# Layer 0 parameter rows and SGU matrices turned by VectorE block transposes and DRAM block moves instead of TensorE, with bank 6's user list and the order of the A projection adjusted

A Trainium2 kernel in raw Bass, reviewed for correctness before it was run.

## The reference

~~~python
import jax, jax.numpy as jnp
from jax import lax
import numpy as np
D_MODEL = 1024
BATCH = 1
SEQ = 256
DEPTH = 2
POOL_GROUPS = 4
POOL_GROUP_DIM = 64
POOL_WINDOWS = (2, 4, 8, 16)
POOL_DIM = POOL_GROUPS * POOL_GROUP_DIM
ATT_HEADS = 8
HEAD_DIM = 64
ATT_DIM = ATT_HEADS * HEAD_DIM
MOBA_BLOCK = 256
MOBA_TOPK = 3
MOBA_Q_CHUNK = 64
ROPE_THETA = 10000.0
SGU_GROUPS = 4
SGU_GROUP_DIM = 64
SGU_DIM = SGU_GROUPS * SGU_GROUP_DIM
SGU_CHUNK = 128
CONV_DIM = 256
CONV_WIDTH = 31
N_BRANCH = 4
FF_DIM = -(-8 * D_MODEL // (3 * 256)) * 256
IN_DIM = POOL_DIM + 3 * ATT_DIM + 2 * SGU_DIM + 2 * CONV_DIM
EPS = 1e-6
NEG = -1e30
kernel_name = 'hybrid_pool_moba_sgu_conv_gated_block'
def rms_norm(x, g):
    xf = x.astype(jnp.float32)
    y = xf * lax.rsqrt(jnp.mean(xf * xf, axis=-1, keepdims=True) + EPS)
    return (y * g.astype(jnp.float32)).astype(x.dtype)
def layer_norm(x, g, b):
    xf = x.astype(jnp.float32)
    mu = jnp.mean(xf, axis=-1, keepdims=True)
    var = jnp.mean(jnp.square(xf - mu), axis=-1, keepdims=True)
    y = (xf - mu) * lax.rsqrt(var + EPS)
    return (y * g.astype(jnp.float32) + b.astype(jnp.float32)).astype(x.dtype)
def rope(x, positions):
    half = HEAD_DIM // 2
    inv_freq = 1.0 / (ROPE_THETA ** (jnp.arange(half, dtype=jnp.float32) / half))
    ang = positions.astype(jnp.float32)[..., None] * inv_freq
    cos = jnp.cos(ang)[:, :, None, :]
    sin = jnp.sin(ang)[:, :, None, :]
    xf = x.astype(jnp.float32)
    x1, x2 = xf[..., :half], xf[..., half:]
    out = jnp.concatenate([x1 * cos - x2 * sin, x2 * cos + x1 * sin], axis=-1)
    return out.astype(x.dtype)
def pool_mixer(xa, pool_w, pool_scale):
    B, S, _ = xa.shape
    xf = xa.astype(jnp.float32).reshape(B, S, POOL_GROUPS, POOL_GROUP_DIM)
    cs = jnp.cumsum(xf, axis=1)
    t = jnp.arange(S)
    outs = []
    for g, w in enumerate(POOL_WINDOWS):
        c = cs[:, :, g]
        lagged = jnp.pad(c, ((0, 0), (w, 0), (0, 0)))[:, :S]
        cnt = jnp.minimum(t + 1, w).astype(jnp.float32)[None, :, None]
        outs.append((c - lagged) / cnt - xf[:, :, g])
    pooled = jnp.stack(outs, axis=2)
    mixed = jnp.einsum('bsgc,gcd->bsgd', pooled, pool_w.astype(jnp.float32))
    return (mixed.reshape(B, S, POOL_DIM) * pool_scale.astype(jnp.float32)).astype(xa.dtype)
def moba_attention(q, k, v):
    B, S, H, Dh = q.shape
    s_pad = -(-S // MOBA_BLOCK) * MOBA_BLOCK
    pad = ((0, 0), (0, s_pad - S), (0, 0), (0, 0))
    q, k, v = jnp.pad(q, pad), jnp.pad(k, pad), jnp.pad(v, pad)
    nb = s_pad // MOBA_BLOCK
    nq = s_pad // MOBA_Q_CHUNK
    top = min(MOBA_TOPK, nb)
    scale = HEAD_DIM ** -0.5
    kb = k.transpose(0, 2, 1, 3).reshape(B, H, nb, MOBA_BLOCK, Dh)
    vb = v.transpose(0, 2, 1, 3).reshape(B, H, nb, MOBA_BLOCK, Dh)
    kmean = jnp.mean(kb.astype(jnp.float32), axis=3)
    q_chunks = q.transpose(0, 2, 1, 3).reshape(B, H, nq, MOBA_Q_CHUNK, Dh).transpose(2, 0, 1, 3, 4)
    b_idx = jnp.arange(B)[:, None, None, None]
    h_idx = jnp.arange(H)[None, :, None, None]
    blk_ids = jnp.arange(nb)
    key_off = jnp.arange(MOBA_BLOCK)
    q_off = jnp.arange(MOBA_Q_CHUNK)
    def one_chunk(args):
        c, qc = args
        qf = qc.astype(jnp.float32)
        blk = (c * MOBA_Q_CHUNK) // MOBA_BLOCK
        gate = jnp.einsum('bhqd,bhnd->bhqn', qf, kmean)
        gate = jnp.where(blk_ids < blk, gate, NEG)
        _, sel = lax.top_k(gate, top)
        sel_valid = sel < blk
        ks = kb[b_idx, h_idx, sel].astype(jnp.float32)
        vs = vb[b_idx, h_idx, sel].astype(jnp.float32)
        s_sel = jnp.einsum('bhqd,bhqnkd->bhqnk', qf, ks) * scale
        s_sel = jnp.where(sel_valid[..., None], s_sel, NEG).reshape(B, H, MOBA_Q_CHUNK, top * MOBA_BLOCK)
        k_own = lax.dynamic_index_in_dim(kb, blk, axis=2, keepdims=False).astype(jnp.float32)
        v_own = lax.dynamic_index_in_dim(vb, blk, axis=2, keepdims=False).astype(jnp.float32)
        s_own = jnp.einsum('bhqd,bhkd->bhqk', qf, k_own) * scale
        q_pos = c * MOBA_Q_CHUNK + q_off
        k_pos = blk * MOBA_BLOCK + key_off
        s_own = jnp.where(k_pos[None, :] <= q_pos[:, None], s_own, NEG)
        p = jax.nn.softmax(jnp.concatenate([s_sel, s_own], axis=-1), axis=-1)
        p_sel = p[..., :top * MOBA_BLOCK].reshape(B, H, MOBA_Q_CHUNK, top, MOBA_BLOCK)
        p_own = p[..., top * MOBA_BLOCK:]
        o = jnp.einsum('bhqnk,bhqnkd->bhqd', p_sel, vs) + jnp.einsum('bhqk,bhkd->bhqd', p_own, v_own)
        return o.astype(qc.dtype)
    out = lax.map(one_chunk, (jnp.arange(nq), q_chunks))
    out = out.transpose(1, 0, 3, 2, 4).reshape(B, s_pad, H * Dh)
    return out[:, :S]
def spatial_gating(z, norm_g, norm_b, w_s, b_s):
    B, S, _ = z.shape
    u, v = z[..., :SGU_DIM], z[..., SGU_DIM:]
    v = layer_norm(v, norm_g, norm_b)
    nc = S // SGU_CHUNK
    vc = v.astype(jnp.float32).reshape(B, nc, SGU_CHUNK, SGU_GROUPS, SGU_GROUP_DIM)
    mask = jnp.tril(jnp.ones((SGU_CHUNK, SGU_CHUNK), dtype=bool))
    ws = jnp.where(mask[None], w_s.astype(jnp.float32), 0.0)
    f = jnp.einsum('gts,bnsgc->bntgc', ws, vc) + b_s.astype(jnp.float32).T[None, None, :, :, None]
    return (u.astype(jnp.float32) * f.reshape(B, S, SGU_DIM)).astype(z.dtype)
def conv_module(xd, conv_w, conv_b, norm_g, norm_b):
    a, g = xd[..., :CONV_DIM], xd[..., CONV_DIM:]
    h = a * jax.nn.sigmoid(g)
    h = lax.conv_general_dilated(
        h, conv_w[:, None, :], window_strides=(1,), padding=[(CONV_WIDTH - 1, 0)],
        dimension_numbers=('NWC', 'WIO', 'NWC'), feature_group_count=CONV_DIM) + conv_b
    return jax.nn.silu(layer_norm(h, norm_g, norm_b))
def setup_inputs(seed: int = 0) -> dict:
    key = jax.random.key(seed)
    ks = jax.random.split(key, 32)
    L, D = DEPTH, D_MODEL
    def nrm(k, shape, scale):
        return jax.random.normal(k, shape, jnp.float32) * scale
    x = nrm(ks[0], (BATCH, SEQ, D), 1.0)
    positions = (jax.random.randint(ks[1], (BATCH, 1), 0, 1024) + jnp.arange(SEQ)[None, :]).astype(jnp.int32)
    return {
        'x': x,
        'positions': positions,
        'norm_mix_g': 1.0 + nrm(ks[2], (L, D), 0.05),
        'w_in': nrm(ks[3], (L, D, IN_DIM), D ** -0.5),
        'w_gate': nrm(ks[4], (L, D, N_BRANCH * D), D ** -0.5),
        'b_gate': nrm(ks[5], (L, N_BRANCH * D), 0.1),
        'pool_w': nrm(ks[6], (L, POOL_GROUPS, POOL_GROUP_DIM, POOL_GROUP_DIM), POOL_GROUP_DIM ** -0.5),
        'pool_scale': 1.0 + nrm(ks[7], (L, POOL_DIM), 0.1),
        'sgu_norm_g': 1.0 + nrm(ks[8], (L, SGU_DIM), 0.05),
        'sgu_norm_b': nrm(ks[9], (L, SGU_DIM), 0.02),
        'sgu_w': nrm(ks[10], (L, SGU_GROUPS, SGU_CHUNK, SGU_CHUNK), SGU_CHUNK ** -0.5),
        'sgu_b': 1.0 + nrm(ks[11], (L, SGU_GROUPS, SGU_CHUNK), 0.1),
        'conv_w': nrm(ks[12], (L, CONV_WIDTH, CONV_DIM), CONV_WIDTH ** -0.5),
        'conv_b': nrm(ks[13], (L, CONV_DIM), 0.02),
        'conv_norm_g': 1.0 + nrm(ks[14], (L, CONV_DIM), 0.05),
        'conv_norm_b': nrm(ks[15], (L, CONV_DIM), 0.02),
        'w_proj_a': nrm(ks[16], (L, POOL_DIM, D), POOL_DIM ** -0.5),
        'w_proj_b': nrm(ks[17], (L, ATT_DIM, D), ATT_DIM ** -0.5),
        'w_proj_c': nrm(ks[18], (L, SGU_DIM, D), SGU_DIM ** -0.5),
        'w_proj_d': nrm(ks[19], (L, CONV_DIM, D), CONV_DIM ** -0.5),
        'w_o': nrm(ks[20], (L, D, D), D ** -0.5),
        'norm_ffn_g': 1.0 + nrm(ks[21], (L, D), 0.05),
        'w_ffn_in': nrm(ks[22], (L, D, 2 * FF_DIM), D ** -0.5),
        'w_ffn_out': nrm(ks[23], (L, FF_DIM, D), FF_DIM ** -0.5),
        'final_norm_g': 1.0 + nrm(ks[24], (D,), 0.05),
    }
def reference(x, positions, norm_mix_g, w_in, w_gate, b_gate, pool_w, pool_scale,
              sgu_norm_g, sgu_norm_b, sgu_w, sgu_b, conv_w, conv_b, conv_norm_g, conv_norm_b,
              w_proj_a, w_proj_b, w_proj_c, w_proj_d, w_o, norm_ffn_g, w_ffn_in, w_ffn_out,
              final_norm_g):
    B, S, D = x.shape
    splits = np.cumsum([POOL_DIM, ATT_DIM, ATT_DIM, ATT_DIM, 2 * SGU_DIM]).tolist()
    for l in range(DEPTH):
        xn = rms_norm(x, norm_mix_g[l])
        proj = xn @ w_in[l]
        xa, q, k, v, zc, xd = jnp.split(proj, splits, axis=-1)
        q = rope(q.reshape(B, S, ATT_HEADS, HEAD_DIM), positions)
        k = rope(k.reshape(B, S, ATT_HEADS, HEAD_DIM), positions)
        v = v.reshape(B, S, ATT_HEADS, HEAD_DIM)
        ya = pool_mixer(xa, pool_w[l], pool_scale[l])
        yb = moba_attention(q, k, v)
        yc = spatial_gating(jax.nn.gelu(zc), sgu_norm_g[l], sgu_norm_b[l], sgu_w[l], sgu_b[l])
        yd = conv_module(xd, conv_w[l], conv_b[l], conv_norm_g[l], conv_norm_b[l])
        gates = jax.nn.sigmoid((xn @ w_gate[l] + b_gate[l]).astype(jnp.float32)).reshape(B, S, N_BRANCH, D)
        merged = (gates[:, :, 0] * (ya @ w_proj_a[l]) + gates[:, :, 1] * (yb @ w_proj_b[l])
                  + gates[:, :, 2] * (yc @ w_proj_c[l]) + gates[:, :, 3] * (yd @ w_proj_d[l]))
        x = x + merged.astype(x.dtype) @ w_o[l]
        hn = rms_norm(x, norm_ffn_g[l])
        gu = hn @ w_ffn_in[l]
        x = x + (jax.nn.silu(gu[..., :FF_DIM]) * gu[..., FF_DIM:]) @ w_ffn_out[l]
    return rms_norm(x, final_norm_g)
_drawn_inputs = setup_inputs
def setup_inputs(seed=0):
    import zlib
    import numpy as np
    out = dict(_drawn_inputs(seed))
    spreads = {}
    factors = {'sgu_norm_g': 3.877,
     'sgu_norm_b': 8.0,
     'conv_b': 3.351,
     'conv_norm_b': 6.914,
     'conv_norm_g': 3.013}
    for name, (base, spread) in spreads.items():
        noise = np.random.default_rng([zlib.crc32(name.encode()), seed]).standard_normal(out[name].shape)
        drawn = base * np.exp(spread * noise) if base else spread * noise
        out[name] = __import__('jax').numpy.asarray(drawn.astype(out[name].dtype))
    for name, factor in factors.items():
        out[name] = (out[name] * factor).astype(out[name].dtype)
    return out
~~~

## The kernel before

This version passed the check below.

Parts that the change does not touch are left out, as marked.

~~~python
from contextlib import ExitStack
import numpy as np
import concourse.bass as bass
from concourse import mybir
ALU = mybir.AluOpType
ACT = mybir.ActivationFunctionType
AX = mybir.AxisListType
F32 = mybir.dt.float32
F32R = mybir.dt.float32r
BF16 = mybir.dt.bfloat16
I32 = mybir.dt.int32
P = 128
EPS = 1e-6
NEG = -1e30
WINDOWS = (2, 4, 8, 16)
HEAD_DIM = 64
ROPE_THETA = 10000.0
PAD = 16
RING = 3
UC = 256
W_IN_UNITS = (("q", 256), ("q", 512), ("k", 768), ("k", 1024), ("sgu_v", 2048), ("glu_gate", 2560),
              ("glu_in", 2304), ("v0", 1280), ("v1", 1280), ("sgu_u", 1792), ("pool", 0))
V_BANK = (3, 0)
N_IN = len(W_IN_UNITS)
U_GATE = N_IN
GATE_BRANCH = (0, 2, 1, 3)
U_PROJ_A = U_GATE + 12
U_PROJ_C = U_PROJ_A + 1
U_PROJ_B = U_PROJ_A + 2
U_PROJ_D = U_PROJ_A + 4
U_GATE_D = U_PROJ_A + 5
U_WO = U_GATE_D + 4
U_FFN = U_WO + 4
FF_STEPS = 11
UNITS = U_FFN + 3 * FF_STEPS
USES = UNITS // RING
FF_ITERS = 4
U_LOOP = U_FFN + 2
U_TAIL = U_LOOP + 6 * FF_ITERS
J_TAIL = 1 + 2 * FF_ITERS
ORDER_A = tuple((U_PROJ_A + i) % 4 for i in range(4))
def gate_of(u):
    if U_GATE <= u < U_PROJ_A:
        i, dp = divmod(u - U_GATE, 4)
        return GATE_BRANCH[i], dp
    if U_GATE_D <= u < U_WO:
        return 3, u - U_GATE_D
    return None
LINE = 16
SLACK = 8 * LINE
def ffn_kind(u):
    if u < U_LOOP:
        return "GU"[u - U_FFN]
    return "O" if u == UNITS - 1 else "GUO"[(u - U_LOOP) % 3]
NARROW, NATURAL = (1, 7), (7, 1)
FFN_OUT = ((7, 5), (6, 6))
# ... lines 57 to 64 left out
ATT = (10, 12, 14, 17)
SCORES_AT = (10, 10, 14, 14)
SCORE_BANK = (4, 6, 4, 6)
FOLD_BANK = 0
PV_AT = 21
PV_BANK = (3, 7, 4, 6)
PT_DMAS = 4
FOLD_AT, POOL_AT, POOL_BANK = 10, 14, (1, 0)
def bank_users(b):
    if b >= 4:
        return []
    users = [(u, f"unit{u}") for u in range(U_PROJ_A) if u % 4 == b]
    users += [(PV_AT, f"PV{hp}") for hp in range(4) if PV_BANK[hp] == b]
    users += [(POOL_AT, "pool")] if b in POOL_BANK else []
    users += [(FOLD_AT, "F")] if b == FOLD_BANK else []
    return [what for _, what in sorted(users)] + ["A", "B", f"unit{U_GATE_D + b}"]
BANKS = {b: bank_users(b) for b in range(4)}
FFN_FROM = [len(BANKS[b]) for b in range(4)]
for b in range(4):
    BANKS[b] += [f"ffn{j}" for j in range(b % 2, FF_STEPS, 2)]
BANKS[4] = ["S0", "S2", "PV2", "C", "D", "stat2"]
BANKS[5] = ["S0", "S2", "cT1", "C", "D"]
BANKS[6] = ["R1", "par", "wsT", "S1", "S3", "PV3", "C", "D"]
BANKS[7] = ["stat1", "S1", "S3", "PV1", "C", "D"]
TAPS = {7: 1, 9: 1, 11: 2, 12: 1, 13: 3, 14: 1, 15: 4, 16: 3, 17: 3, 18: 4, 19: 4, 20: 4}
POOL_TAPS_FIRST = 8
CONV_BUFS = 4
ACT_TAPS = {7: 4, 8: 4, 9: 2, 10: 2, 13: 3, 14: 2, 15: 3, 16: 4, 17: 3, 18: 4}
ROWS = {"pool_scale": (0, 2), "conv_b": (2, 2), "conv_norm_g": (4, 2), "conv_norm_b": (6, 2), "conv_w": (8, 62),
        "b_gate": (70, 32)}
N_ROWS = 102
DVE_CHAIN = 141
POOL_CHAIN_PER_LAYER = 10
TAIL_LINKS = 3
LAST_ORDER = (0, 2, 1, 3)
def spread_sum(l, n):
    return (l, n) != (0, 0)
FFN_BLOCKS = [tuple(range(32 * i // 24, 32 * (i + 1) // 24)) for i in range(24)]
ROWS_OUT = ((slice(0, 512),), (slice(0, 256), slice(256, 512)))
def build(nc, T, out, inv_freq, inv_count):
    L, D, IN_DIM = T["w_in"].shape
    S = T["x"].shape[1]
    FF = T["w_ffn_out"].shape[1]
    KT = D // P
    TT = S // P
    CW = T["conv_w"].shape[1]
    HP = 4
    SCALE = float(HEAD_DIM) ** -0.5
    assert FF == FF_STEPS * UC and UNITS % RING == 0 and U_LOOP % RING == 2
    with ExitStack() as ctx:
        def sb(name, shape, dt=F32):
            return ctx.enter_context(nc.sbuf_tensor(name, shape, dt))
        def sem(name):
            return ctx.enter_context(nc.semaphore(name))
# ... lines 119 to 139 left out
        diag = trig[:, 2, :].rearrange("p (t s) -> p t s", t=TT)
        def part(owner, a, shape):
            flat = owner.rearrange("p k s -> p (k s)") if len(owner.shape) == 3 else owner
            n = int(np.prod(shape))
            return flat[:, a:a + n].rearrange("p (i j) -> p i j", j=shape[-1]) if len(shape) == 2 else flat[:, a:a + n]
        swapped = gates[:, 0:KT, :]
        swish_t, glu_t = conv_a, yd_f
        prob_blocks = [[nc.dram_tensor(f"prob_blocks{l}{hp}", [P, 6 * P], F32).ap() for hp in range(HP)] for l in range(L)]
        probs = part(sq[:, :, :], 0, [6 * P])
        turned = [part(trig[:, :, :], 0, [6 * P]), part(gates[:, 26:29, :], 0, [6 * P])]
        probsT = [part(sq[:, :, :], 6 * P, [6 * P]), part(qk[:, 0:3, :], 0, [6 * P]),
                  part(gates[:, 29:32, :], 0, [6 * P]), part(qk[:, 3:6, :], 0, [6 * P])]
        conv_n = part(sq[:, :, :], 12 * P, [TT, 256])
        conv_q = part(sq[:, :, :], 12 * P, [4 * P])
        conv_t = part(sq[:, :, :], 0, [4 * P])
        conv_turned = turned[0][:, 0:4 * P]
        conv_blocks = [nc.dram_tensor(f"conv_blocks{l}", [P, 4 * P], F32).ap() for l in range(L)]
        E = PAD + S
        g_b = gates[:, KT:2 * KT, :]
        s2, s4 = part(g_b, 0, [2, E]), part(g_b, 2 * E, [2, E])
        s8, s16 = part(g_b, 4 * E, [E]), part(g_b, E, [E])
        conv_p = gates[:, 2 * KT - 2:2 * KT, :]
        g_d = gates[:, 3 * KT:4 * KT, :]
        zv, zu = g_d[:, 0:2, :], g_d[:, 2:4, :]
        yc_f, ya_f, pooled = g_d[:, 4:6, :], g_d[:, 0:2, :], g_d[:, 6:8, :]
        mtmp = part(qk[:, :, :], 0, [2, 2 * S])
        ff_g, ff_a = (qk[:, 2 * i:2 * i + 2, :] for i in range(2))
        rows = sb("rows", [P, P])
        rows_t = sb("rows_t", [P, P])
# ... lines 169 to 195 left out
        banks = ctx.enter_context(nc.psum_tensor("bank", [P, 8, 512], F32))
# ... lines 197 to 215 left out
        table_ready = sem("table_ready")
        glu_ready = sem("glu_ready")
        gelu_done = sem("gelu_done")
        gate_ready = sem("gate_ready")
        rden_ready = sem("rden_ready")
        pj_done = sem("pj_done")
        ydp_done = sem("ydp_done")
        swish_ready = sem("swish_ready")
        silu_done = sem("silu_done")
        ffs_ready = sem("ffs_ready")
        act_hi_ready = sem("act_hi_ready")
        act_lo_ready = sem("act_lo_ready")
        par_done = sem("par_done")
        swap_in = [sem(f"swap_in{i}") for i in range(4)]
        rope_ready = sem("rope_ready")
        tri_ready = sem("tri_ready")
        wst_done = sem("wst_done")
        vn_ready = sem("vn_ready")
        f_done = sem("f_done")
        yc_ready = sem("yc_ready")
        pooled_ready = sem("pooled_ready")
        pool_done = sem("pool_done")
        conv_tap = sem("conv_tap")
        conv_mul = sem("conv_mul")
        conv_tap2 = sem("conv_tap2")
        ct1_done = sem("ct1_done")
        conv_turned_ready = sem("conv_turned_ready")
        conv_out = sem("conv_out")
        conv_in = sem("conv_in")
# ... lines 245 to 282 left out
        pre_const = sem("pre_const")
        tail_chain = sem("tail_chain")
        ssq_ready = sem("ssq_ready")
        base_ready = sem("base_ready")
        root_ready = sem("root_ready")
        times_g = sem("times_g")
        out_act = sem("out_act")
        out_dve = sem("out_dve")
        pre_pe = sem("pre_pe")
        x_turned = sem("x_turned")
        rows_turned = sem("rows_turned")
        mats_turned = sem("mats_turned")
        x_added = sem("x_added")
        out_done = sem("out_done")
        def free_at(l, b, what, after=False):
            return l * len(BANKS[b]) + (BANKS[b].index(what) + (2 if after else 1))
        def x_at(l, n, i):
            return l * 8 + 4 * n + i - 3
        def split_parts(l, u, slot, n=None):
            a, b = home(l, u)
            hi, lo = w_hi[slot][:, a:a + 8 * UC], w_lo[slot][:, b:b + 8 * UC]
            return (hi, lo) if n is None else tuple(t.rearrange("p (k n) -> p k n", n=n) for t in (hi, lo))
        def kview(t):
            return t[:, :].rearrange("p (k n) -> p k n", n=UC)
        def head_blocks(t, i):
# ... lines 308 to 331 left out
        def load_rows(queue, l):
            for name, (r0, k) in ROWS.items():
# ... lines 334 to 336 left out
                else:
                    src = src.rearrange("(r p) -> r p", p=P)
                queue.dma_start(rows[r0:r0 + k, :], src).then_inc(rows_in[l], 16)
        def load_mats(queue, l):
            queue.dma_start(ws_nat[:, :, :], T["sgu_w"][l].rearrange("g t s -> t g s")).then_inc(mats_in[l], 16)
            queue.dma_start(ln_g[:, :], T["sgu_norm_g"][l].partition_broadcast(P)).then_inc(mats_in[l], 16)
            queue.dma_start(ln_b[:, :], T["sgu_norm_b"][l].partition_broadcast(P)).then_inc(mats_in[l], 16)
            for g in range(4):
# ... lines 345 to 347 left out
                queue.dma_start(pool_w[rows_of, g // 2, half], T["pool_w"][l, g]).then_inc(mats_in[l], 16)
        def store(queue, dp, cs=slice(0, 512)):
            queue.dma_start(quarter_of(out[0].rearrange("(t p) d -> p t d", p=P), dp)[:, cs],
                            quarter_of(o_nat, dp)[:, cs]).then_inc(out_done, 16)
        block = ctx.enter_context(nc.Block())
        @block.sync
        def _(sp):
# ... lines 355 to 359 left out
            def swap(l, i):
                sp.wait_ge(bank_free[i], free_at(l, i, f"unit{i}", True))
                sp.sem_inc(swap_claimed, 1)
                src = qk[:, 2 * i:2 * i + 2, :]
# ... lines 364 to 387 left out
            def part_k(w, l, kh, c0):
                return w[l].rearrange("(h k p) n -> h p k n", p=P, h=2)[kh, :, :, c0:c0 + 512]
            def down(l, r0):
                return T["w_ffn_out"][l].rearrange("(j k p) n -> j p k n", p=P, k=2)[r0]
            def ffn_load(l, kind, j, slot, use):
# ... lines 393 to 461 left out
            for n, (t, cs) in enumerate(parts):
                sp.wait_ge(out_dve, n + 1)
                store(sp, 2 + t, cs)
            sp.wait_ge(out_done, 16 * (TT + len(parts)))
        @block.gpsimd
        def _(pool):
            nc.gpsimd.memset(zeros[:, :], 0.0).then_inc(pre_const, 1)
            nc.gpsimd.memset(ident[:, :], 0.0).then_inc(pre_const, 1)
            pool.wait_ge(pre_const, 2)
            nc.gpsimd.affine_select(out=ident[:, :], in_=ident[:, :], compare_op=ALU.not_equal, fill=1.0,
                                    base=0, pattern=[[-1, P]], channel_multiplier=1).then_inc(pre_const, 1)
# ... lines 473 to 477 left out
            nc.gpsimd.memset(xa[:, :, 0:PAD], 0.0).then_inc(pre_const, 1)
            pool.wait_ge(pre_const, 5)
            nc.gpsimd.affine_select(out=causal[:, :], in_=causal[:, :], compare_op=ALU.is_ge, fill=NEG,
                                    base=0, pattern=[[-1, P]], channel_multiplier=1).then_inc(pre_const, 1)
            pool.sem_inc(madd_done, 1)
            pool.wait_ge(params_free, 1)
            pool.wait_ge(raw_full[2], 16)
            load_rows(pool, 0)
            pool.wait_ge(raw_full[0], 16 * 2)
            pool.dma_start(icnt[:, :, :], inv_count).then_inc(icnt_in, 16)
            pool.dma_start(rows[N_ROWS:N_ROWS + L * KT, :], T["norm_ffn_g"].rearrange("l (r p) -> (l r) p", p=P))\
                .then_inc(ffn_gain_in, 16)
            n = [0]
            def link(l, ins):
                n[0] += 1
                ins.then_inc(pool_chain, 1)
                pool.wait_ge(pool_chain, n[0])
            def conv_taps2(l, w0, w1):
                for w in range(w0, w1):
                    pool.wait_ge(conv_mul, l * CW + w + 1)
                    tmp = conv_m(w)
                    if w == 0:
                        cb = ROWS["conv_b"][0] + 1
                        ins = nc.gpsimd.tensor_tensor(conv_a[:, 1, :], tmp, par[:, cb:cb + 1].to_broadcast([P, S]),
                                                      ALU.add)
                    else:
                        pool.wait_ge(conv_tap2, l * CW + w)
                        ins = nc.gpsimd.tensor_tensor(conv_a[:, 1, :], conv_a[:, 1, :], tmp, ALU.add)
                    ins.then_inc(conv_tap2, 1)
            for l in range(L):
                if l > 0:
                    pool.wait_ge(params_free, l + 1)
                    load_rows(pool, l)
                load_mats(pool, l)
                pool.wait_ge(mats_in[l], 16 * 11)
                pool.sem_inc(mats_seen, 1)
                nc.gpsimd.affine_select(out=ws_nat[:, :, :], in_=ws_nat[:, :, :], compare_op=ALU.is_ge, fill=0.0,
                                        base=0, pattern=[[0, 4], [-1, P]], channel_multiplier=1).then_inc(tri_ready, 1)
                conv_taps2(l, 0, POOL_TAPS_FIRST)
                pool.wait_ge(bank_free[2], free_at(l, 2, "unit10", True))
                pool.wait_ge(icnt_in, 16)
                link(l, nc.gpsimd.tensor_tensor(s2[:, :, 1:E], xa[:, :, 1:E], xa[:, :, 0:E - 1], ALU.add))
                link(l, nc.gpsimd.tensor_tensor(s4[:, :, 4:E], s2[:, :, 4:E], s2[:, :, 2:E - 2], ALU.add))
                link(l, nc.gpsimd.tensor_tensor(s8[:, 8:E], s4[:, 1, 8:E], s4[:, 1, 4:E - 4], ALU.add))
                link(l, nc.gpsimd.tensor_tensor(s16[:, 16:E], s8[:, 16:E], s8[:, 8:E - 8], ALU.add))
                for g, total in enumerate((s2[:, 0], s4[:, 0], s8, s16)):
                    half = slice(64 * (g % 2), 64 * (g % 2) + 64)
                    mean = pooled[half, 0, :] if g < 2 else total[half, PAD:E]
                    link(l, nc.gpsimd.tensor_tensor(mean, total[half, PAD:E], icnt[half, g // 2, :], ALU.mult))
                link(l, nc.gpsimd.tensor_tensor(pooled[64:128, 1, :], s8[0:64, PAD:E], xa[0:64, 1, PAD:E], ALU.subtract))
                link(l, nc.gpsimd.tensor_tensor(pooled[0:64, 1, :], s16[64:128, PAD:E], xa[64:128, 1, PAD:E],
# ... lines 529 to 532 left out
                for i in range(8):
                    dp = i % 4
                    b, which = (4 + dp, "C") if i < 4 else (dp, "B")
                    pool.wait_ge(bank_free[b], free_at(l, b, which, True))
                    m = gates[:, 2 * dp:2 * dp + 2, :].rearrange("p f s -> p (f s)")
                    nc.gpsimd.tensor_tensor(m, m, mtmp[:, i % 2, :], ALU.add).then_inc(madd_done, 1)
            assert n[0] == L * POOL_CHAIN_PER_LAYER
        @block.scalar
        def _(act):
# ... lines 542 to 547 left out
            for b in range(4):
                act.sem_inc(bank_free[b], 1)
            def copy(o, i):
                return nc.scalar.activation(o, i, ACT.Copy)
            def split(l, u, use=None):
                slot, use = u % RING, u // RING if use is None else use
                act.wait_ge(raw_full[slot], (l * USES + use + 1) * 16)
                act.wait_ge(w_used[slot], l * USES + use + 1)
                copy(split_parts(l, u, slot)[0], raw[slot][:, :]).then_inc(hi_ready[slot], 1)
            def xg_hi(l, n, i):
                act.wait_ge(x_ready, x_at(l, n, i))
# ... lines 559 to 567 left out
            def rms_copy():
                act.wait_ge(rms_done, 1)
                copy(rms_b[:, 0, :], bank[6][:, 0:S]).then_inc(bank_free[6], 1)
            def unit_done(l, u):
                act.wait_ge(w_used[u % RING], l * USES + (u // RING + 2))
            def evac(l, u):
                b = u % 4
                if u < 4:
                    unit_done(l, u)
                    copy(qk[:, 2 * u:2 * u + 2, :], low(b)).then_inc(bank_free[b], 1)
                elif u == 4:
                    unit_done(l, u)
# ... lines 580 to 589 left out
                elif u == 5:
                    act.wait_ge(bank_free[b], free_at(l, b, "unit5", True))
                    nc.scalar.activation(glu_t[:, :, :], glu_t[:, :, :], ACT.Tanh, scale=0.5).then_inc(glu_ready, 1)
                elif u == 9:
                    act.wait_ge(bank_free[b], free_at(l, b, "unit9", True))
                    nc.scalar.activation(zu, zu, ACT.Gelu_apprx_tanh).then_inc(gelu_done, 1)
                elif gate_of(u):
                    branch, dp = gate_of(u)
                    act.wait_ge(bank_free[b], free_at(l, b, f"unit{u}", True))
                    for f in range(2):
                        k = branch * KT + 2 * dp + f
# ... lines 601 to 619 left out
            def merged_hi(l, i):
                act.wait_ge(merged_ready, l * 4 + i + 1)
                copy(y_hi[:, 2 * i:2 * i + 2, :], gates[:, 2 * i:2 * i + 2, :]).then_inc(act_hi_ready, 1)
            def tables():
                act.wait_ge(angles_ready, 1)
                nc.scalar.activation(sin_r[:, 0, :], angles[:, 0, :], ACT.Sin)
                nc.scalar.activation(cos_r[:, 0, :], angles[:, 1, :], ACT.Sin).then_inc(table_ready, 1)
            def misc(l, u):
                if l == 0 and 1 <= u < 4:
                    keep_x(3 - u)
                if u == 1 and l > 0:
                    tables()
                if u == 4:
                    if l == 0:
                        act.wait_ge(par_done, 1)
                    else:
                        act.wait_ge(rows_turned, 16)
                    turned_rows = bank[6] if l == 0 else rows_t
                    r0, k = ROWS["conv_w"][0], ROWS["conv_w"][1] + ROWS["b_gate"][1]
                    if l == 0:
                        copy(gains[:, L * KT:2 * L * KT], bank[6][:, N_ROWS:N_ROWS + L * KT])
                    copy(par[:, 0:r0], turned_rows[:, 0:r0])
                    nc.scalar.activation(par[:, r0:r0 + k], turned_rows[:, r0:r0 + k], ACT.Copy, scale=0.5)
                    r0 = ROWS["conv_norm_g"][0]
                    nc.scalar.activation(half_cn[:, :], turned_rows[:, r0:r0 + 4], ACT.Copy, scale=0.5)\
                        .then_inc(bank_free[6], 1)
                    act.wait_ge(bank_free[6], free_at(l, 6, "par", True))
                if u == 3 and l == 0:
                    rms_copy()
                if u == 7 and l > 0:
                    act.sem_inc(bank_free[6], 1)
                if u == 7 and l == 0:
                    act.wait_ge(wst_done, 1)
                    copy(wsT[:, :, :], bank[6][:, :].rearrange("p (g s) -> p g s", g=4)).then_inc(bank_free[6], 1)
                if u == FOLD_AT + 2:
                    act.wait_ge(yc_ready, l + 1)
                    copy(y_hi[:, 6:8, :], yc_f).then_inc(yhi_ready, 1)
                if u == POOL_AT:
                    for b in POOL_BANK:
                        act.wait_ge(bank_free[b], free_at(l, b, "pool", True))
                    copy(y_hi[:, 0:2, :], ya_f).then_inc(yhi_ready, 1)
                for hp in range(HP) if u == PV_AT else ():
                    act.wait_ge(pv_done, l * HP + hp + 1)
                    copy(y_hi[:, 2 + hp, :], bank[PV_BANK[hp]][:, 0:S]).then_inc(yhi_ready, 1)
                if u in ATT:
                    hp = ATT.index(u)
# ... lines 666 to 692 left out
                if u == 24:
                    act.wait_ge(yd_ready, l + 1)
                    copy(y_hi[:, 8:10, :], yd_f[:, :, :]).then_inc(yhi_ready, 1)
                if u in ACT_TAPS:
                    w0 = sum(ACT_TAPS[v] for v in ACT_TAPS if v < u)
                    for w in range(w0, w0 + ACT_TAPS[u]):
                        if w == 0:
                            act.wait_ge(bank_free[2], free_at(l, 2, "unit6", True))
                        if l or w >= CONV_BUFS:
                            act.wait_ge(conv_tap2, l * CW + w - CONV_BUFS + 1)
# ... lines 703 to 712 left out
            def ffn_silu(l, odd, nth):
                act.wait_ge(bank_free[odd], l * len(BANKS[odd]) + (nth + (FFN_FROM[odd] + 2)))
                nc.scalar.activation(ff_g, ff_g, ACT.Silu).then_inc(silu_done, 1)
            def ffn_hi(l, odd, nth):
                b = 2 + odd
                act.wait_ge(bank_free[b], l * len(BANKS[b]) + (nth + (FFN_FROM[b] + 2)))
                copy(ff_hi[:, odd, :, :], ff_a).then_inc(ffhi_ready, 1)
            def quarter(u, i):
                act.wait_ge(quarter_in[u][i] if i < 3 else raw_full[u], 16)
# ... lines 722 to 741 left out
            def unit2_halves():
                hi = split_parts(0, 2, 2, UC)[0]
                act.wait_ge(half_in, 16)
                act.wait_ge(w_used[2], 1)
                copy(hi[:, 0:4, :], kview(raw[2])[:, 0:4, :]).then_inc(half_hi, 1)
                act.wait_ge(raw_full[2], 16)
                copy(hi[:, 4:8, :], kview(raw[2])[:, 4:8, :]).then_inc(hi_ready[2], 1)
            act.wait_ge(pre_const, 4)
            copy(junk[:, 0, 0:1], ones[:, 0:1])
# ... lines 751 to 758 left out
            def keep_x(i):
                copy(x_res[:, 2 * i:2 * i + 2, :], low(4 + i)).then_inc(bank_free[4 + i], 1)
            def first_norm():
                for i in range(4):
                    act.wait_ge(act_lo_ready, i + 1)
                    nc.scalar.activation(sq[:, 2 * i:2 * i + 2, :], low(4 + i), ACT.Square).then_inc(sq_done, 1)
                keep_x(3)
            first_norm()
# ... lines 767 to 818 left out
            def scaled_half(t):
                act.wait_ge(tail_chain, TAIL_LINKS * (t + 1))
                act.wait_ge(times_g, t + 1)
                o = quarter_of(o_nat, t)
                nc.scalar.activation(o, o, ACT.Copy, scale=st[:, 2 + t:3 + t]).then_inc(out_act, 1)
            last_square(0)
            last_square(1)
# ... lines 826 to 834 left out
        def _(pe):
# ... lines 836 to 839 left out
            def weights(l, slot, use):
                pe.wait_ge(lo_ready[slot], l * USES + use + 2)
            def bank_wait(l, b, what):
                pe.wait_ge(bank_free[b], free_at(l, b, what))
            def unit(l, u, b, a_hi=act_hi, a_lo=act_lo):
                slot = u % RING
# ... lines 846 to 915 left out
            def unit_rows(l, u, b0, in_hi, in_lo, first, last_k, done=None, order=range(4), free=None):
                slot = u % RING
                hi, lo = split_parts(l, u, slot, D)
                for nth, dp in enumerate(order):
                    if free is not None:
                        bank_wait(free[0], b0 + dp, free[1])
                    for f in range(2):
                        fs = slice((2 * dp + f) * P, (2 * dp + f + 1) * P)
# ... lines 924 to 929 left out
            def norm_stat(l, n):
                b, what = (7, "stat1") if n == 0 else (4, "stat2")
                bank_wait(l, b, what)
                pe.wait_ge(ssum_ready, l * 2 + (n + 1))
                if spread_sum(l, n):
# ... lines 935 to 941 left out
            def norm_rms():
                bank_wait(0, 6, "R1")
                pe.wait_ge(diag_ready, 1)
                for t in range(TT):
                    last = nc.tensor.matmul(bank[6][:, t * P:t * P + P], ones[:, :], diag[:, t, :], start=True, stop=True)
                last.then_inc(rms_done, 1)
            def turn_conv(l):
                bank_wait(l, 5, "cT1")
                pe.wait_ge(conv_tap, l * CW + CW)
                pe.wait_ge(conv_tap2, l * CW + CW)
                for t in range(TT):
                    for f in range(2):
                        last = nc.tensor.transpose(bank[5][:, t * 256 + f * P:t * 256 + (f + 1) * P],
                                                   conv_a[:, f, t * P:(t + 1) * P], ident[:, :])
                last.then_inc(ct1_done, 1)
            def misc(l, u):
                if u == 4 and l == 0:
                    pe.wait_ge(rows_in[0], 16 * len(ROWS))
                    bank_wait(0, 6, "par")
                    pe.wait_ge(ffn_gain_in, 16)
                    both = slice(0, N_ROWS + L * KT)
                    nc.tensor.transpose(bank[6][:, both], rows[both, :], ident[both, both])\
                        .then_inc(par_done, 1)
                if u == 1 + (l == 0):
                    norm_stat(l, 0)
                if u == 3 and l == 0:
                    norm_rms()
                if u == 7 and l == 0:
                    bank_wait(0, 6, "wsT")
                    pe.wait_ge(tri_ready, 1)
                    for g in range(4):
                        last = nc.tensor.transpose(bank[6][:, g * P:(g + 1) * P], ws_nat[:, g, :], ident[:, :])
                    last.then_inc(wst_done, 1)
                for hp in [hp for hp in range(HP) if SCORES_AT[hp] == u]:
                    b = SCORE_BANK[hp]
                    if hp == 0:
                        pe.wait_ge(rope_ready, l * 4 + 4)
                    for i in range(2):
                        bank_wait(l, b + i, f"S{hp}")
                    for i in range(2):
                        h = slice(64 * i, 64 * i + 64)
                        nc.tensor.matmul(bank[b + i][:, 0:P], qk[h, hp, 0:P], qk[h, 4 + hp, 0:P], start=True,
                                         stop=False, skip_group_check=True)
                    for i in range(2):
                        h = slice(64 * i, 64 * i + 64)
                        nc.tensor.matmul(bank[b + i][:, P:3 * P], qk[h, hp, P:2 * P], qk[h, 4 + hp, :],
                                         start=False, stop=True, skip_group_check=True).then_inc(s_done, 1)
                if u == FOLD_AT:
                    bank_wait(l, FOLD_BANK, "F")
                    pe.wait_ge(vn_ready, l + 1)
                    if l == 0:
                        pe.wait_ge(bank_free[6], free_at(0, 6, "wsT", True))
                    else:
                        pe.wait_ge(mats_turned, 16)
                    for g in range(4):
                        for t in range(TT):
                            c0 = (g // 2) * S + t * P
                            last = nc.tensor.matmul(bank[FOLD_BANK][64 * (g % 2):64 * (g % 2) + 64, c0:c0 + P],
                                                    zv[:, t, g * 64:(g + 1) * 64], wsT[:, g, :], start=True, stop=True)
                    last.then_inc(f_done, 1)
                for hp in range(HP) if u == PV_AT else ():
                    b = PV_BANK[hp]
                    bank_wait(l, b, f"PV{hp}")
                    pe.wait_ge(pt_in[hp], 16 * PT_DMAS * (l + 1))
                    for i in range(2):
# ... lines 1007 to 1013 left out
                if u == POOL_AT:
                    for b in POOL_BANK:
                        bank_wait(l, b, "pool")
                    pe.wait_ge(pooled_ready, l + 1)
                    for f in range(2):
# ... lines 1019 to 1025 left out
            def ffn_in(l, u, use, b, nth):
                slot = u % RING
                weights(l, slot, use)
                pe.wait_ge(bank_free[b], l * len(BANKS[b]) + (nth + (FFN_FROM[b] + 1)))
                unit(l, u, b)
            def ffn_out(l, u, use, even, j, first=False, last_unit=False):
# ... lines 1032 to 1034 left out
                if first:
                    for b in range(4, 8):
                        pe.wait_ge(bank_free[b], free_at(l, b, {4: "stat2"}.get(b, "D"), True))
                e, done = 0 if even else 1, ydp_done if last_unit else None
                if l < L - 1:
# ... lines 1040 to 1100 left out
            for l in range(L):
                for u in range(U_WO):
# ... lines 1103 to 1105 left out
                    if u == 7:
                        for t in range(TT):
                            bank_wait(l, V_BANK[t], f"unit{7 + t}")
                    elif u != 8 and (u < U_PROJ_A or u >= U_GATE_D):
                        bank_wait(l, u % 4, f"unit{u}")
                    if u == 0:
                        unit_early(l, u, u % 4, l * 12)
# ... lines 1113 to 1121 left out
                for j in range(4):
# ... lines 1123 to 1125 left out
                    if kh == 0:
                        for i in (2 * c, 2 * c + 1):
                            pe.wait_ge(bank_free[i], free_at(l, i, f"unit{U_GATE_D + i}", True))
                    unit_wo(l, u, kh, c)
                g, up = U_FFN % RING, (U_FFN + 1) % RING
# ... lines 1131 to 1161 left out
        def _(dve):
            dve.sem_inc(lo_ready[0], 1)
            dve.sem_inc(params_free, 1)
            V = nc.vector
# ... lines 1166 to 1257 left out
            def misc(l, u):
# ... lines 1259 to 1347 left out
                if u == 21:
# ... lines 1349 to 1360 left out
                    last.then_inc(bank_free[5], 1)
                    dve.wait_ge(bank_free[5], free_at(l, 5, "cT1", True))
                    dve.wait_ge(pt_in[2], 16 * PT_DMAS * (l + 1))
                    V.transpose(conv_turned, conv_q).then_inc(conv_turned_ready, 1)
# ... lines 1365 to 1373 left out
                for hp in range(HP) if u == PV_AT else ():
                    b = PV_BANK[hp]
                    lo_of(y_lo[:, 2 + hp, :], bank[b][:, 0:S], y_hi[:, 2 + hp, :], 3 + hp, l).then_inc(bank_free[b], 1)
                    if hp == HP - 1:
                        dve.wait_ge(bank_free[b], free_at(l, b, f"PV{hp}", True))
                        dve.sem_inc(ylo_ready, 1)
            def gate_in(l, u):
# ... lines 1381 to 1431 left out
            def merge_d(l, i):
# ... lines 1433 to 1435 left out
                gated("D", i, b, g).then_inc(bank_free[b], 1)
                dve.wait_ge(bank_free[b], free_at(l, b, "D", True))
                V.tensor_tensor(m, m, g, ALU.add).then_inc(merged_ready, 1)
            def merged_lo(l, i):
# ... lines 1440 to 1462 left out
            def turn_params(n_block):
                a, b = n_block // 4 % 4, n_block % 4
                ra, rb = slice(32 * a, 32 * a + 32), slice(32 * b, 32 * b + 32)
                if n_block < 16:
                    V.transpose(rows_t[rb, ra], rows[ra, rb]).then_inc(rows_turned, 1)
                else:
                    V.transpose(wsT[rb, :, ra], ws_nat[ra, :, rb]).then_inc(mats_turned, 1)
            def add_x(l, u, t):
                dve.wait_ge(w_used[u % RING], l * USES + (u // RING + 2))
# ... lines 1472 to 1475 left out
            dve.wait_ge(pre_pe, 1)
            V.tensor_copy(gains[:, 0:L * KT], bank[0][:, 0:L * KT]).then_inc(gains_ready, 1)
            dve.wait_ge(gains_ready, 1)
            def quarter(u, i):
# ... lines 1480 to 1549 left out
            for l in range(L):
# ... lines 1551 to 1554 left out
                        x_update(l, 0, i)
                        if i >= 1:
                            xg_lo(l, 0, i - 1)
                    xg_lo(l, 0, 3)
                    split(l, 1)
                    for i in range(1, 4):
                        square_sum(l, 0, i)
                    split(l, 2)
                for u in range(U_FFN):
                    if u == 1:
                        norm_scale(l, 0)
                    if l == 0 and u == 2:
                        position_steps()
                    if l == 0 and u == 3:
                        reduce_angles()
                    misc(l, u)
                    merge(l, u)
                    if u != U_WO + 2:
                        split(l, u + 3)
                norm_scale(l, 1)
                ffn_gate(l, U_FFN % RING, U_FFN // RING, 0)
                split(l, U_FFN + 3)
                ffn_up(l, (U_FFN + 1) % RING, (U_FFN + 1) // RING, 0, 0)
                ffn_lo(l, True, 0)
                def ffn_unit(l, base_u, use0, it, c):
                    ahead = c + 2
                    split(l, base_u + ahead, use0 + ((base_u + ahead) // RING - base_u // RING))
                    use, slot = use0 + ((base_u + c) // RING - base_u // RING), (base_u + c) % RING
# ... lines 1583 to 1589 left out
                if l < L - 1:
                    dve.wait_ge(rows_in[l + 1], 16 * len(ROWS))
                    dve.wait_ge(tri_ready, l + 2)
                    dve.wait_ge(f_done, l + 1)
                else:
# ... lines 1595 to 1618 left out
            def newton(t):
# ... lines 1620 to 1626 left out
                link(None, V.scalar_tensor_tensor(y, y, -3.0, r, ALU.add, ALU.mult))
            def rows_out(t):
                for cs in ROWS_OUT[t]:
                    V.scalar_tensor_tensor(quarter_of(o_nat, 2 + t)[:, cs], bank[6 + t][:, cs], st[:, 2 + t:3 + t],
# ... lines 1631 to 1640 left out
_INS = ["x", "positions", "norm_mix_g", "w_in", "w_gate", "b_gate", "pool_w", "pool_scale", "sgu_norm_g",
        "sgu_norm_b", "sgu_w", "sgu_b", "conv_w", "conv_b", "conv_norm_g", "conv_norm_b", "w_proj_a",
        "w_proj_b", "w_proj_c", "w_proj_d", "w_o", "norm_ffn_g", "w_ffn_in", "w_ffn_out", "final_norm_g"]
def kernel(**inputs):
# ... lines 1645 to 1650 left out
    for name in _INS:
        a = _np.ascontiguousarray(inputs[name])
        arrays[f"in_{name}"] = a
        T[name] = nc.dram_tensor(f"in_{name}", a.shape, _mybir.dt.from_np(a.dtype), kind="ExternalInput").ap()
    S = inputs["x"].shape[1]
    half = HEAD_DIM // 2
    freq = (1.0 / (_np.float32(ROPE_THETA) ** (_np.arange(half, dtype=_np.float32) / half))).astype(_np.float32)
    consts = {
        "inv_freq": _np.tile(_np.concatenate([-freq, freq]), P // HEAD_DIM).reshape(P, 1),
# ... lines 1660 to 1663 left out
    for name, a in consts.items():
        arrays[name] = _np.ascontiguousarray(a)
        aps[name] = nc.dram_tensor(name, a.shape, _mybir.dt.float32, kind="ExternalInput").ap()
    out = nc.dram_tensor("out", inputs["x"].shape, _mybir.dt.float32, kind="ExternalOutput").ap()
# ... lines 1668 to 1671 left out
~~~

## The change

The change takes the layer 0 transposes of the packed parameter rows and of the four masked SGU matrices off TensorE and out of PSUM bank 6. VectorE transposes every 32x32 block in place into idle parts of `sq`. GpSimd DMAs then store the result to DRAM and read the blocks back into `rows_t` and `wsT` at their transposed positions, so both layers now read the same buffers. Bank 6 loses its "wsT" user, and the A projection visits its banks in the order in which they become free.

~~~diff
--- before.py
+++ after.py
@@ -37,9 +37,9 @@
 FF_ITERS = 4
 U_LOOP = U_FFN + 2
 U_TAIL = U_LOOP + 6 * FF_ITERS
 J_TAIL = 1 + 2 * FF_ITERS
-ORDER_A = tuple((U_PROJ_A + i) % 4 for i in range(4))
+ORDER_A = (0, 1, 3, 2)
 def gate_of(u):
     if U_GATE <= u < U_PROJ_A:
         i, dp = divmod(u - U_GATE, 4)
         return GATE_BRANCH[i], dp
@@ -83,9 +83,9 @@
 for b in range(4):
     BANKS[b] += [f"ffn{j}" for j in range(b % 2, FF_STEPS, 2)]
 BANKS[4] = ["S0", "S2", "PV2", "C", "D", "stat2"]
 BANKS[5] = ["S0", "S2", "cT1", "C", "D"]
-BANKS[6] = ["R1", "par", "wsT", "S1", "S3", "PV3", "C", "D"]
+BANKS[6] = ["R1", "par", "S1", "S3", "PV3", "C", "D"]
 BANKS[7] = ["stat1", "S1", "S3", "PV1", "C", "D"]
 TAPS = {7: 1, 9: 1, 11: 2, 12: 1, 13: 3, 14: 1, 15: 4, 16: 3, 17: 3, 18: 4, 19: 4, 20: 4}
 POOL_TAPS_FIRST = 8
 CONV_BUFS = 4
@@ -152,8 +152,12 @@
         conv_n = part(sq[:, :, :], 12 * P, [TT, 256])
         conv_q = part(sq[:, :, :], 12 * P, [4 * P])
         conv_t = part(sq[:, :, :], 0, [4 * P])
         conv_turned = turned[0][:, 0:4 * P]
+        row_blocks = nc.dram_tensor("row_blocks", [P, P], F32).ap()
+        mat_blocks = nc.dram_tensor("mat_blocks", [P, 4 * P], F32).ap()
+        row_turns = part(sq[:, :, :], 6 * P, [P])
+        mat_turns = part(sq[:, :, :], 8 * P, [4 * P])
         conv_blocks = [nc.dram_tensor(f"conv_blocks{l}", [P, 4 * P], F32).ap() for l in range(L)]
         E = PAD + S
         g_b = gates[:, KT:2 * KT, :]
         s2, s4 = part(g_b, 0, [2, E]), part(g_b, 2 * E, [2, E])
@@ -224,13 +228,11 @@
         silu_done = sem("silu_done")
         ffs_ready = sem("ffs_ready")
         act_hi_ready = sem("act_hi_ready")
         act_lo_ready = sem("act_lo_ready")
-        par_done = sem("par_done")
         swap_in = [sem(f"swap_in{i}") for i in range(4)]
         rope_ready = sem("rope_ready")
         tri_ready = sem("tri_ready")
-        wst_done = sem("wst_done")
         vn_ready = sem("vn_ready")
         f_done = sem("f_done")
         yc_ready = sem("yc_ready")
         pooled_ready = sem("pooled_ready")
@@ -291,8 +293,14 @@
         pre_pe = sem("pre_pe")
         x_turned = sem("x_turned")
         rows_turned = sem("rows_turned")
         mats_turned = sem("mats_turned")
+        rows_blocked = sem("rows_blocked")
+        rows_out = sem("rows_out")
+        rows_back = sem("rows_back")
+        mats_blocked = sem("mats_blocked")
+        mats_out = sem("mats_out")
+        mats_back = sem("mats_back")
         x_added = sem("x_added")
         out_done = sem("out_done")
         def free_at(l, b, what, after=False):
             return l * len(BANKS[b]) + (BANKS[b].index(what) + (2 if after else 1))
@@ -508,12 +516,29 @@
                 if l > 0:
                     pool.wait_ge(params_free, l + 1)
                     load_rows(pool, l)
                 load_mats(pool, l)
+                if l == 0:
+                    pool.wait_ge(rows_blocked, 1)
+                    pool.dma_start(row_blocks, row_turns).then_inc(rows_out, 16)
+                    pool.wait_ge(rows_out, 16)
+                    for b in range(4):
+                        pool.dma_start(rows_t[32 * b:32 * b + 32, :].rearrange("k (a y) -> k a y", a=4),
+                                       row_blocks.rearrange("(a k) (b y) -> b k a y", a=4, b=4)[b])\
+                            .then_inc(rows_back, 16)
                 pool.wait_ge(mats_in[l], 16 * 11)
                 pool.sem_inc(mats_seen, 1)
                 nc.gpsimd.affine_select(out=ws_nat[:, :, :], in_=ws_nat[:, :, :], compare_op=ALU.is_ge, fill=0.0,
                                         base=0, pattern=[[0, 4], [-1, P]], channel_multiplier=1).then_inc(tri_ready, 1)
+                if l == 0:
+                    pool.wait_ge(mats_blocked, 1)
+                    pool.dma_start(mat_blocks, mat_turns).then_inc(mats_out, 16)
+                    pool.wait_ge(mats_out, 16)
+                    for g in range(4):
+                        for b in range(4):
+                            pool.dma_start(wsT[32 * b:32 * b + 32, g, :].rearrange("k (a y) -> k a y", a=4),
+                                           mat_blocks.rearrange("(a k) (g b y) -> g b k a y", a=4, g=4, b=4)[g, b])\
+                                .then_inc(mats_back, 16)
                 conv_taps2(l, 0, POOL_TAPS_FIRST)
                 pool.wait_ge(bank_free[2], free_at(l, 2, "unit10", True))
                 pool.wait_ge(icnt_in, 16)
                 link(l, nc.gpsimd.tensor_tensor(s2[:, :, 1:E], xa[:, :, 1:E], xa[:, :, 0:E - 1], ALU.add))
@@ -630,28 +655,22 @@
                 if u == 1 and l > 0:
                     tables()
                 if u == 4:
                     if l == 0:
-                        act.wait_ge(par_done, 1)
+                        act.wait_ge(rows_back, 16 * 4)
                     else:
                         act.wait_ge(rows_turned, 16)
-                    turned_rows = bank[6] if l == 0 else rows_t
                     r0, k = ROWS["conv_w"][0], ROWS["conv_w"][1] + ROWS["b_gate"][1]
                     if l == 0:
-                        copy(gains[:, L * KT:2 * L * KT], bank[6][:, N_ROWS:N_ROWS + L * KT])
-                    copy(par[:, 0:r0], turned_rows[:, 0:r0])
-                    nc.scalar.activation(par[:, r0:r0 + k], turned_rows[:, r0:r0 + k], ACT.Copy, scale=0.5)
+                        copy(gains[:, L * KT:2 * L * KT], rows_t[:, N_ROWS:N_ROWS + L * KT])
+                    copy(par[:, 0:r0], rows_t[:, 0:r0])
+                    nc.scalar.activation(par[:, r0:r0 + k], rows_t[:, r0:r0 + k], ACT.Copy, scale=0.5)
                     r0 = ROWS["conv_norm_g"][0]
-                    nc.scalar.activation(half_cn[:, :], turned_rows[:, r0:r0 + 4], ACT.Copy, scale=0.5)\
+                    nc.scalar.activation(half_cn[:, :], rows_t[:, r0:r0 + 4], ACT.Copy, scale=0.5)\
                         .then_inc(bank_free[6], 1)
                     act.wait_ge(bank_free[6], free_at(l, 6, "par", True))
                 if u == 3 and l == 0:
                     rms_copy()
-                if u == 7 and l > 0:
-                    act.sem_inc(bank_free[6], 1)
-                if u == 7 and l == 0:
-                    act.wait_ge(wst_done, 1)
-                    copy(wsT[:, :, :], bank[6][:, :].rearrange("p (g s) -> p g s", g=4)).then_inc(bank_free[6], 1)
                 if u == FOLD_AT + 2:
                     act.wait_ge(yc_ready, l + 1)
                     copy(y_hi[:, 6:8, :], yc_f).then_inc(yhi_ready, 1)
                 if u == POOL_AT:
@@ -954,25 +973,12 @@
                         last = nc.tensor.transpose(bank[5][:, t * 256 + f * P:t * 256 + (f + 1) * P],
                                                    conv_a[:, f, t * P:(t + 1) * P], ident[:, :])
                 last.then_inc(ct1_done, 1)
             def misc(l, u):
-                if u == 4 and l == 0:
-                    pe.wait_ge(rows_in[0], 16 * len(ROWS))
-                    bank_wait(0, 6, "par")
-                    pe.wait_ge(ffn_gain_in, 16)
-                    both = slice(0, N_ROWS + L * KT)
-                    nc.tensor.transpose(bank[6][:, both], rows[both, :], ident[both, both])\
-                        .then_inc(par_done, 1)
                 if u == 1 + (l == 0):
                     norm_stat(l, 0)
                 if u == 3 and l == 0:
                     norm_rms()
-                if u == 7 and l == 0:
-                    bank_wait(0, 6, "wsT")
-                    pe.wait_ge(tri_ready, 1)
-                    for g in range(4):
-                        last = nc.tensor.transpose(bank[6][:, g * P:(g + 1) * P], ws_nat[:, g, :], ident[:, :])
-                    last.then_inc(wst_done, 1)
                 for hp in [hp for hp in range(HP) if SCORES_AT[hp] == u]:
                     b = SCORE_BANK[hp]
                     if hp == 0:
                         pe.wait_ge(rope_ready, l * 4 + 4)
@@ -989,9 +995,9 @@
                 if u == FOLD_AT:
                     bank_wait(l, FOLD_BANK, "F")
                     pe.wait_ge(vn_ready, l + 1)
                     if l == 0:
-                        pe.wait_ge(bank_free[6], free_at(0, 6, "wsT", True))
+                        pe.wait_ge(mats_back, 16 * 16)
                     else:
                         pe.wait_ge(mats_turned, 16)
                     for g in range(4):
                         for t in range(TT):
@@ -1563,11 +1569,16 @@
                 for u in range(U_FFN):
                     if u == 1:
                         norm_scale(l, 0)
                     if l == 0 and u == 2:
+                        dve.wait_ge(rows_in[0], 16 * len(ROWS))
+                        dve.wait_ge(ffn_gain_in, 16)
+                        V.transpose(row_turns, rows[:, :]).then_inc(rows_blocked, 1)
                         position_steps()
                     if l == 0 and u == 3:
                         reduce_angles()
+                        dve.wait_ge(tri_ready, 1)
+                        V.transpose(mat_turns, ws_nat[:, :, :].rearrange("p g s -> p (g s)")).then_inc(mats_blocked, 1)
                     misc(l, u)
                     merge(l, u)
                     if u != U_WO + 2:
                         split(l, u + 3)
~~~

## The check

The check is the build for the chip, then a run in the instruction-level simulator with its race detector on. The run must end, and the outputs must be finite and agree with the reference within bounds. The ways it can end:

A. it passes
B. a data race: two accesses to the same memory (SBUF, PSUM or DRAM) that nothing orders, a PSUM bank conflict among them
C. a semaphore race: a wait that different increments can meet, or an increment or clear that is not ordered with a wait and can change what the wait sees
D. deadlock or hang: instructions wait on each other for ever, whether the build finds the cycle, the simulator stops, or the run times out
E. NaN or inf turns up in an output or on the way
F. wrong values: finite, but they differ from the reference by more than the check allows
G. a read of memory that was never written or still holds another tile's data, or an access out of bounds
H. the build refuses the kernel: no space, an operand or instruction that the hardware rules do not allow, or a check of the builder such as low-precision accumulation
I. the chip stops the program with an error

## The review, before the run

**Layout.** VectorE transposes each 32x32 block without moving it (the Trainium skill, "VectorE: DVE Perf Modes"). So `row_turns[32a+k, 32b+y] = rows[32a+y, 32b+k]`. The read-back `"(a k) (b y) -> b k a y"` puts that at `rows_t[32b+k, 32a+y]`, which is the transpose. The matrices follow the same rule with `"(a k) (g b y) -> g b k a y"`: `wsT[32b+k, g, 32a+y] = ws_nat[32a+y, g, 32b+k]`. Partitions are always dim 0 on the SBUF side and the last dim is contiguous. The [128, 512] form already exists in `V.transpose(conv_turned, conv_q)`.

**DRAM round trip.** `rows_out` and `mats_out` are each one DMA of 16, waited on before the reads are issued. `rows_back` gets 4 x 16 = 64 against `16 * 4`. `mats_back` gets 16 x 16 = 256 against `16 * 16`. Both waits take the full total, so no partial count can satisfy them.

**Scratch in `sq`.** `row_turns` is columns 768–895 and `mat_turns` is 1024–1535, disjoint from each other. The earlier squares are consumed before `norm_scale(l, 0)` at u=1, which precedes both transposes on VectorE. The next visible writer is `probsT[0]` (768–1535), filled by DMA after the u=10 scores.
- PE issues those scores before its `mats_back` wait, so that wait does not order them.
- The order comes through the convolution. Pool waits on `mats_out` before `conv_taps2`. ScalarE's tap w=4 at u=8 waits for `conv_tap2 >= 1`. ScalarE reaches the u=10 softmax only after that, and the `probsT[0]` DMA follows it.

**Deadlock.** VectorE at u=2 waits for `rows_in[0]` (6 DMAs, 96) and `ffn_gain_in`. Pool issues the gain load after `raw_full[0] >= 32`, which is unit 3's load. VectorE already needed that load for `split(l, 3)` at u=0. Pool then waits for `rows_blocked` and the mats DMAs (11 x 16) before its own select. VectorE at u=3 waits for `tri_ready`, which needs nothing from VectorE later than u=2. That wait stands after `reduce_angles()`, so the tables are not held up. ScalarE's `rows_back` wait at u=4 depends only on the u=2 transpose. No cycle was found.

**Bank 6.** The list now has 7 users. Layer 0 starts at 1 from `keep_x(2)`, reaches 2 at `rms_copy` and 3 at the `half_cn` increment. `free_at(0, 6, "S1")` is 3. Both old "wsT" increments, the layer 0 copy and the layer 1 `sem_inc`, are removed with the list entry, so layer 1 stays in step: S1 needs 10. The layer 1 R1 increment is in omitted code and was already needed.

**Reuse.** Pool itself waits for `rows_blocked` and `mats_blocked`, so its layer 1 loads cannot overtake the transposes. Layer 1's `rows_t` blocks come long after ScalarE's u=4 reads. `wsT` is rewritten only after `f_done`, which follows PE's `mats_back` wait.

**Uninitialised data.** Rows 118–127 of `rows` may be unwritten, and the full transpose reads them. The old layer 1 `turn_params` read the same rows in its 16 blocks and passed. Only columns 0–117 of `rows_t` are used.

**`ORDER_A`.** (0, 1, 3, 2) matches the last users unit20, unit21, PV0 and unit22. Waits are per bank, and PE issues all four of those users before the A projection, so the order closes no cycle. VectorE must take the same constant; that code is not shown, but the name suggests it is shared.

**Names.** The semaphore `rows_out` and VectorE's local `def rows_out(t)` are in different scopes.

**Least trusted place.** This is `row_turns` being live during `position_steps()`. If that omitted code used columns 768–895 of `sq` as scratch, it would race with the store DMA. Nothing shown says it does.

Chances: A 74%, B 8%, C 2%, D 4%, E 3%, F 4%, G 2%, H 2%, I 1%.

Forecast: A

## The result

The version passed the check. It also gave the right result on a Trainium2 chip.

## Why

The version passed and gave the right result on the chip, so the check found no missing order; the orders that the printed code shows are set out below. No run with a part left out is shown. Each "would" below is reasoned from the code and was not run.

**Block geometry.** VectorE transposes inside each 32x32 block, so `row_turns[32a+k, 32b+y]` holds `rows[32a+y, 32b+k]`. The read-back view `"(a k) (b y) -> b k a y"` sends that element to partition `32b+k`, column `32a+y`, which completes the transpose. The matrices do the same with `g` added. Swapping `a` and `b` in the view would leave misplaced parameters, and could bring rows 118–127 of `rows` into columns that are used. Values are only moved, so there is no new rounding.

**The DRAM round trip.** `pool.wait_ge(rows_out, 16)` and `pool.wait_ge(mats_out, 16)` stand between the store and the loads that read it. The Trainium skill's page on DMA says a shared queue does not order a DMA behind an earlier one whose bytes it reads, so these waits are required. The readers take the full totals: 4 x 16 = 64 on `rows_back` and 16 x 16 = 256 on `mats_back`. A smaller number could be met while a block was still in flight.

**Bank 6.** The list has 7 users. In layer 0 `keep_x(2)` gives 1, `rms_copy` gives 2 and the `half_cn` activation gives 3. S1 needs `free_at(0, 6, "S1")` = 3. In layer 1 S1 needs 7 + 3 = 10.

The entry "wsT" and both of its increments had to go together. With the entry kept, S1 would need 4 while the count stood at 3. PE would then stop at its S1 wait, which comes before the S1 matmuls, and the next increment is due only after S1 is consumed. With the layer 1 `sem_inc` kept, the count would run one ahead, and S3's wait for 11 could be met before S1 was consumed.

**Scratch in `sq`.** `row_turns` is columns 768–895 and `mat_turns` is 1024–1535. Both lie inside `probsT[0]`, columns 768–1535. Pool passes `pool.wait_ge(mats_out, 16)` before `conv_taps2(l, 0, POOL_TAPS_FIRST)`. ScalarE's tap 4 belongs to u=8, and `act.wait_ge(conv_tap2, l * CW + w - CONV_BUFS + 1)` there asks for 1. ScalarE's first attention step is at u=10, so it comes after the store has read the scratch. Had the store been placed after the first eight taps, this route would no longer order the two.

**Source reuse.** Pool waits for `rows_blocked` and `mats_blocked` in layer 0, so its own layer 1 loads into `rows` and `ws_nat` follow the transposes. VectorE waits for `tri_ready` before it reads `ws_nat`. Without that wait the transpose would race with the masking select.

**Progress.** VectorE's wait on `tri_ready` is at u=3. Before Pool issues that select, Pool needs `rows_blocked`, which VectorE gives at u=2. Pool's later wait on `mats_blocked` comes after the select. The waits therefore alternate forward and close no cycle.

**`ORDER_A`.** (0, 1, 3, 2) follows the banks' last users before "A": unit20, unit21, PV0, unit22. PE's waits are per bank.

**Not settled by the code shown.** The bodies of `position_steps()` and `norm_scale`, the writer of `probsT[0]` and VectorE's use of `ORDER_A` are in omitted lines. Rows 118–127 of `rows` may or may not be written before the full transpose. The result shows only that none of this fails the check.

## On a chip

A simulator pass leaves open whether a DRAM read-back that follows its store is safe under real DMA timing; the code waits for the full completion count, which the skill's DMA page names as the ordering a kernel has. The chip result reported is right, but nothing shown says how many runs it covers.

## The review in hindsight

The forecast was right. Three steps carried it. The bank 6 count was worked out with the new list (S1 at 3, then 10) and checked against the removal of both old increments. The read-back views were written out by index. The `sq` overlap was traced to an actual order.

That last step is the strongest. The review noticed that PE's `mats_back` wait does not order the scores, since they are issued before it. It then found a route through `mats_out`, `conv_taps2` and ScalarE's tap 4, whose last link, the `probsT[0]` DMA after the softmax, is in omitted code.

The doubt about `position_steps()` using the same columns rested on omitted code, was marked as such, and did not come true. One sentence is firmer than the printed code allows: "The earlier squares are consumed before `norm_scale(l, 0)` at u=1". The body of `norm_scale` and the non-spread branch of `norm_stat` are left out, so that step was likely rather than shown. The agreement of VectorE with `ORDER_A` was inferred from the name, and the review said so.

## What to carry to other kernels

When work leaves a PSUM bank whose turns are counted by position in a list, check that the list entry and every increment made for it go together, in every layer, and recount the next user's wait. When idle memory is borrowed as scratch, find the next writer and name the chain of waits from the last read of the scratch to that write; a wait that merely looks related may come too late. A DMA that reads back what another DMA stored has to be ordered behind it: a shared queue does not do that, and a wait on the full completion count in between, as here, does.
